# Gate sigmoid moved into the PSUM evacuation, weight-ring slots re-phased, and the expert loop's transposes reassigned to other PSUM banks

A Trainium2 kernel in raw Bass, reviewed for correctness before it was run.

## The reference

~~~python
import math
import jax
import jax.numpy as jnp
from jax import lax
import numpy as np
D_MODEL = 1024
BATCH = 1
SEQ = 256
DEPTH = 1
SSD_EXPAND = 2
SSD_D_INNER = SSD_EXPAND * D_MODEL
SSD_HEAD_DIM = 64
SSD_HEADS = SSD_D_INNER // SSD_HEAD_DIM
SSD_GROUPS = 8
SSD_HEADS_PER_GROUP = SSD_HEADS // SSD_GROUPS
SSD_STATE = 128
SSD_CONV = 5
SSD_CHUNK = 128
SSD_CONV_DIM = SSD_D_INNER + 2 * SSD_GROUPS * SSD_STATE
SSD_NORM_EPS = 1e-5
POOL_WIDTH = D_MODEL
POOL_WINDOWS = (2, 4, 8, 16)
POOL_GROUPS = len(POOL_WINDOWS)
POOL_GROUP_DIM = POOL_WIDTH // POOL_GROUPS
N_BRANCHES = 2
IN_PROJ_SIZES = (SSD_D_INNER, SSD_CONV_DIM, SSD_HEADS, SSD_HEADS, POOL_WIDTH, N_BRANCHES * D_MODEL)
IN_PROJ_DIM = sum(IN_PROJ_SIZES)
MOE_GROUPS = 4
MOE_EXPERTS_PER_GROUP = 8
MOE_EXPERTS = MOE_GROUPS * MOE_EXPERTS_PER_GROUP
MOE_TOP_K = 2
MOE_HIDDEN = 512
DEEPNORM_ALPHA = (2.0 * DEPTH) ** 0.25
DEEPNORM_BETA = (8.0 * DEPTH) ** -0.25
LN_EPS = 1e-5
N_ADA = 6
kernel_name = 'hybrid_bissd_multipool_hmoe_block'
def _layernorm(x):
    xf = x.astype(jnp.float32)
    mu = jnp.mean(xf, axis=-1, keepdims=True)
    var = jnp.mean(jnp.square(xf - mu), axis=-1, keepdims=True)
    return ((xf - mu) * lax.rsqrt(var + LN_EPS)).astype(x.dtype)
def _modulate(x, shift, scale):
    return _layernorm(x) * (1.0 + scale[:, None, :]) + shift[:, None, :]
def _post_ln(v, g, b):
    return _layernorm(v) * g + b
def _split_cols(p, sizes):
    idx = np.cumsum(np.array(sizes))[:-1].tolist()
    return jnp.split(p, idx, axis=-1)
def _dwconv_centred(u, w, b):
    k = w.shape[0]
    pad = k // 2
    out = lax.conv_general_dilated(u, w[:, None, :], window_strides=(1,), padding=[(pad, pad)],
                                   dimension_numbers=('NWC', 'WIO', 'NWC'),
                                   feature_group_count=u.shape[-1])
    return out + b
def _segsum(a):
    t = a.shape[-1]
    cs = jnp.cumsum(a, axis=-1)
    seg = cs[..., :, None] - cs[..., None, :]
    mask = jnp.tril(jnp.ones((t, t), dtype=bool))
    return jnp.where(mask, seg, -jnp.inf)
def _ssd_scan(xh, dt_raw, bm, cm, a_log, dt_bias):
    bsz, seq, g, r, p = xh.shape
    n = bm.shape[-1]
    q = SSD_CHUNK
    nc = seq // q
    dt = jax.nn.softplus(dt_raw.astype(jnp.float32) + dt_bias.astype(jnp.float32)).reshape(bsz, seq, g, r)
    a = -jnp.exp(a_log.astype(jnp.float32)).reshape(g, r)
    da = (dt * a).reshape(bsz, nc, q, g, r)
    xc = (xh * dt[..., None].astype(xh.dtype)).reshape(bsz, nc, q, g, r, p)
    bc = bm.reshape(bsz, nc, q, g, n)
    cc = cm.reshape(bsz, nc, q, g, n)
    a_cs = jnp.cumsum(da, axis=2)
    seg_l = jnp.exp(_segsum(jnp.transpose(da, (0, 3, 4, 1, 2)))).astype(xh.dtype)
    cb = jnp.einsum('bclgn,bcsgn->bgcls', cc, bc)
    scores = cb[:, :, None] * seg_l
    y_diag = jnp.einsum('bgrcls,bcsgrp->bclgrp', scores, xc)
    decay_states = jnp.exp(a_cs[:, :, -1:] - a_cs).astype(xh.dtype)
    states = jnp.einsum('bclgn,bclgrp->bcgrpn', bc, xc * decay_states[..., None])
    chunk_decay = jnp.exp(a_cs[:, :, -1]).astype(xh.dtype)
    def step(h, inp):
        s_c, d_c = inp
        return h * d_c[..., None, None] + s_c, h
    h0 = jnp.zeros((bsz, g, r, p, n), xh.dtype)
    _, h_in = lax.scan(step, h0, (jnp.moveaxis(states, 1, 0), jnp.moveaxis(chunk_decay, 1, 0)))
    h_in = jnp.moveaxis(h_in, 0, 1)
    decay_out = jnp.exp(a_cs).astype(xh.dtype)
    y_off = jnp.einsum('bclgn,bcgrpn->bclgrp', cc, h_in) * decay_out[..., None]
    return (y_diag + y_off).reshape(bsz, seq, g, r, p)
def _ssd_branch(z, xbc, dt_f, dt_b, conv_w, conv_b, a_log_f, a_log_b, dt_bias_f, dt_bias_b, d_skip, norm_g):
    bsz, seq, _ = z.shape
    xbc = jax.nn.silu(_dwconv_centred(xbc, conv_w, conv_b))
    xs, bm, cm = jnp.split(xbc, [SSD_D_INNER, SSD_D_INNER + SSD_GROUPS * SSD_STATE], axis=-1)
    xh = xs.reshape(bsz, seq, SSD_GROUPS, SSD_HEADS_PER_GROUP, SSD_HEAD_DIM)
    bm = bm.reshape(bsz, seq, SSD_GROUPS, SSD_STATE)
    cm = cm.reshape(bsz, seq, SSD_GROUPS, SSD_STATE)
    flip = lambda t: jnp.flip(t, axis=1)
    y_fwd = _ssd_scan(xh, dt_f, bm, cm, a_log_f, dt_bias_f)
    y_bwd = flip(_ssd_scan(flip(xh), flip(dt_b), flip(bm), flip(cm), a_log_b, dt_bias_b))
    y = y_fwd + y_bwd + xh * d_skip.reshape(SSD_GROUPS, SSD_HEADS_PER_GROUP, 1)
    yg = (y.reshape(bsz, seq, SSD_D_INNER) * jax.nn.silu(z)).reshape(bsz, seq, SSD_GROUPS, SSD_D_INNER // SSD_GROUPS)
    yf = yg.astype(jnp.float32)
    yn = yf * lax.rsqrt(jnp.mean(jnp.square(yf), axis=-1, keepdims=True) + SSD_NORM_EPS)
    return yn.reshape(bsz, seq, SSD_D_INNER).astype(z.dtype) * norm_g
def _pool_branch(u, pool_w, pool_scale):
    bsz, seq, _ = u.shape
    ug = u.reshape(bsz, seq, POOL_GROUPS, POOL_GROUP_DIM)
    cs = jnp.pad(jnp.cumsum(ug.astype(jnp.float32), axis=1), ((0, 0), (1, 0), (0, 0), (0, 0)))
    t = jnp.arange(seq)
    outs = []
    for gi, w in enumerate(POOL_WINDOWS):
        lo = jnp.clip(t - w // 2, 0, seq)
        hi = jnp.clip(t + w // 2, 0, seq)
        cg = cs[:, :, gi]
        cnt = (hi - lo).astype(jnp.float32)[None, :, None]
        outs.append((cg[:, hi] - cg[:, lo]) / cnt)
    pooled = jnp.stack(outs, axis=2).astype(u.dtype)
    mixed = jnp.einsum('bsgc,gcd->bsgd', pooled - ug, pool_w)
    return mixed.reshape(bsz, seq, POOL_WIDTH) * pool_scale
def _hier_moe(h, wg, bg, we, be, w_gate, w_up, w_down):
    bsz, seq, d = h.shape
    tok = h.reshape(bsz * seq, d)
    g_prob = jax.nn.softmax((tok @ wg + bg).astype(jnp.float32), axis=-1)
    g_w, g_idx = lax.top_k(g_prob, 1)
    e_logits = (tok @ we + be).astype(jnp.float32).reshape(-1, MOE_GROUPS, MOE_EXPERTS_PER_GROUP)
    e_in = jnp.take_along_axis(e_logits, g_idx[:, :, None], axis=1)[:, 0]
    e_w, e_idx = lax.top_k(jax.nn.softmax(e_in, axis=-1), MOE_TOP_K)
    e_w = e_w / jnp.sum(e_w, axis=-1, keepdims=True)
    weights = g_w * e_w
    expert_ids = g_idx * MOE_EXPERTS_PER_GROUP + e_idx
    combine = jnp.sum(jax.nn.one_hot(expert_ids, MOE_EXPERTS, dtype=jnp.float32) * weights[..., None],
                      axis=1).astype(tok.dtype)
    out = jnp.zeros_like(tok)
    for e in range(MOE_EXPERTS):
        he = jax.nn.silu(tok @ w_gate[e]) * (tok @ w_up[e])
        out = out + combine[:, e:e + 1] * (he @ w_down[e])
    return out.reshape(bsz, seq, d)
def _dt_bias_init(k, shape):
    dt = jnp.exp(jax.random.uniform(k, shape, jnp.float32, minval=math.log(1e-3), maxval=math.log(1e-1)))
    return dt + jnp.log(-jnp.expm1(-dt))
def setup_inputs(seed: int = 0) -> dict:
    key = jax.random.key(seed)
    ks = jax.random.split(key, 30)
    L = DEPTH
    def nrm(k, shape, scale):
        return jax.random.normal(k, shape, jnp.float32) * scale
    return {
        'x': nrm(ks[0], (BATCH, SEQ, D_MODEL), 1.0),
        'c': nrm(ks[1], (BATCH, D_MODEL), 1.0),
        'w_ada': nrm(ks[2], (L, D_MODEL, N_ADA * D_MODEL), 0.5 * D_MODEL ** -0.5),
        'b_ada': nrm(ks[3], (L, N_ADA * D_MODEL), 0.01),
        'w_in': nrm(ks[4], (L, D_MODEL, IN_PROJ_DIM), D_MODEL ** -0.5),
        'conv_w': nrm(ks[5], (L, SSD_CONV, SSD_CONV_DIM), SSD_CONV ** -0.5),
        'conv_b': nrm(ks[6], (L, SSD_CONV_DIM), 0.01),
        'a_log_f': jnp.log(jax.random.uniform(ks[7], (L, SSD_HEADS), jnp.float32, minval=1.0, maxval=16.0)),
        'a_log_b': jnp.log(jax.random.uniform(ks[8], (L, SSD_HEADS), jnp.float32, minval=1.0, maxval=16.0)),
        'dt_bias_f': _dt_bias_init(ks[9], (L, SSD_HEADS)),
        'dt_bias_b': _dt_bias_init(ks[10], (L, SSD_HEADS)),
        'd_skip': 1.0 + nrm(ks[11], (L, SSD_HEADS), 0.1),
        'ssd_norm_g': 1.0 + nrm(ks[12], (L, SSD_D_INNER), 0.1),
        'w_ssd_out': nrm(ks[13], (L, SSD_D_INNER, D_MODEL), SSD_D_INNER ** -0.5),
        'pool_w': nrm(ks[14], (L, POOL_GROUPS, POOL_GROUP_DIM, POOL_GROUP_DIM), POOL_GROUP_DIM ** -0.5),
        'pool_scale': 1.0 + nrm(ks[15], (L, POOL_WIDTH), 0.1),
        'w_pool_out': nrm(ks[16], (L, POOL_WIDTH, D_MODEL), POOL_WIDTH ** -0.5),
        'gate_b': nrm(ks[17], (L, N_BRANCHES * D_MODEL), 0.01),
        'w_o': nrm(ks[18], (L, D_MODEL, D_MODEL), DEEPNORM_BETA * D_MODEL ** -0.5),
        'ln1_g': 1.0 + nrm(ks[19], (L, D_MODEL), 0.1),
        'ln1_b': nrm(ks[20], (L, D_MODEL), 0.01),
        'router_wg': nrm(ks[21], (L, D_MODEL, MOE_GROUPS), D_MODEL ** -0.5),
        'router_bg': nrm(ks[22], (L, MOE_GROUPS), 0.01),
        'router_we': nrm(ks[23], (L, D_MODEL, MOE_EXPERTS), D_MODEL ** -0.5),
        'router_be': nrm(ks[24], (L, MOE_EXPERTS), 0.01),
        'exp_w_gate': nrm(ks[25], (L, MOE_EXPERTS, D_MODEL, MOE_HIDDEN), D_MODEL ** -0.5),
        'exp_w_up': nrm(ks[26], (L, MOE_EXPERTS, D_MODEL, MOE_HIDDEN), D_MODEL ** -0.5),
        'exp_w_down': nrm(ks[27], (L, MOE_EXPERTS, MOE_HIDDEN, D_MODEL), DEEPNORM_BETA * MOE_HIDDEN ** -0.5),
        'ln2_g': 1.0 + nrm(ks[28], (L, D_MODEL), 0.1),
        'ln2_b': nrm(ks[29], (L, D_MODEL), 0.01),
    }
def reference(x, c, w_ada, b_ada, w_in, conv_w, conv_b, a_log_f, a_log_b, dt_bias_f, dt_bias_b, d_skip,
              ssd_norm_g, w_ssd_out, pool_w, pool_scale, w_pool_out, gate_b, w_o, ln1_g, ln1_b,
              router_wg, router_bg, router_we, router_be, exp_w_gate, exp_w_up, exp_w_down, ln2_g, ln2_b):
    for l in range(DEPTH):
        mod = jax.nn.silu(c) @ w_ada[l] + b_ada[l]
        sh1, sc1, g1, sh2, sc2, g2 = jnp.split(mod, N_ADA, axis=-1)
        h = _modulate(x, sh1, sc1)
        z, xbc, dt_f, dt_b, u_pool, gate_logits = _split_cols(h @ w_in[l], IN_PROJ_SIZES)
        y_ssd = _ssd_branch(z, xbc, dt_f, dt_b, conv_w[l], conv_b[l], a_log_f[l], a_log_b[l],
                            dt_bias_f[l], dt_bias_b[l], d_skip[l], ssd_norm_g[l]) @ w_ssd_out[l]
        y_pool = _pool_branch(u_pool, pool_w[l], pool_scale[l]) @ w_pool_out[l]
        g_ssd, g_pool = jnp.split(jax.nn.sigmoid(gate_logits + gate_b[l]), N_BRANCHES, axis=-1)
        mix = (g_ssd * y_ssd + g_pool * y_pool) @ w_o[l]
        x = _post_ln(DEEPNORM_ALPHA * x + g1[:, None, :] * mix, ln1_g[l], ln1_b[l])
        h2 = _modulate(x, sh2, sc2)
        y_moe = _hier_moe(h2, router_wg[l], router_bg[l], router_we[l], router_be[l],
                          exp_w_gate[l], exp_w_up[l], exp_w_down[l])
        x = _post_ln(DEEPNORM_ALPHA * x + g2[:, None, :] * y_moe, ln2_g[l], ln2_b[l])
    return x
_drawn_inputs = setup_inputs
def setup_inputs(seed=0):
    import zlib
    import numpy as np
    out = dict(_drawn_inputs(seed))
    spreads = {}
    factors = {'b_ada': 8.0,
     'conv_b': 8.0,
     'a_log_f': 24.888,
     'a_log_b': 26.4,
     'dt_bias_f': 22.776,
     'dt_bias_b': 22.784,
     'd_skip': 8.0,
     'ssd_norm_g': 6.294,
     'pool_scale': 6.504,
     'gate_b': 23.997,
     'ln1_b': 5.661,
     'router_bg': 42.211,
     'router_be': 54.935,
     'ln2_b': 5.878}
    for name, (base, spread) in spreads.items():
        noise = np.random.default_rng([zlib.crc32(name.encode()), seed]).standard_normal(out[name].shape)
        drawn = base * np.exp(spread * noise) if base else spread * noise
        out[name] = jnp.asarray(drawn.astype(out[name].dtype))
    for name, factor in factors.items():
        out[name] = (out[name] * factor).astype(out[name].dtype)
    return out
~~~

## The kernel before

This version passed the check below.

Parts that the change does not touch are left out, as marked.

~~~python
from contextlib import ExitStack
import numpy as np
import concourse.bass as bass
from concourse import mybir
F32 = mybir.dt.float32
I32 = mybir.dt.int32
F32R = mybir.dt.float32r
ALU = mybir.AluOpType
ACT = mybir.ActivationFunctionType
AX = mybir.AxisListType
P = 128
T = 256
TT = T // P
D = 1024
KD = D // P
DI = 2 * D
NX = DI // P
GROUPS = 8
HPG = 4
HEADS = GROUPS * HPG
HD = 64
TAPS = 5
PAD = TAPS // 2
CH = 128
NC = T // CH
WINDOWS = (2, 4, 8, 16)
WMAX = max(WINDOWS) // 2
EG, EPG = 4, 8
NE = EG * EPG
HID = 512
KH = HID // P
C = 64
NPAIR = NE // 2
PASSES = T // C
ALPHA = 2.0 ** 0.25
EPS = 1e-5
CW = 512
BIG = 1.0e30
# ... lines 39 to 43 left out
CONST_COLS = dict(ident=P, tri_f=P, tri_b=P, strict=P, ones=P, every32=P, slot=PASSES * C, rev4=EG, rev8=EPG,
                  edge=len(WINDOWS) * 2 * WMAX)
PARAM_COLS = dict(conv_w=32 * TAPS, conv_b=32, norm_g=NX, pool_scale=KD, gate_b=2 * KD, b_ada=6 * KD, d_skip=NX,
# ... lines 47 to 53 left out
CONST_AT, CONST_W = columns(CONST_COLS)
PARAM_AT, PARAM_W = columns(PARAM_COLS)
def build(nc, t_in, consts_d, params_d, router_b, out_d):
# ... lines 57 to 60 left out
    cs_d = nc.dram_tensor("cs_scratch", (2 * HEADS, T), F32, kind="Internal").ap()
    with ExitStack() as ctx:
        arena_start = -(-nc.sbuf_base // 32) * 32
        arena = ctx.enter_context(nc.sbuf_tensor("arena", [P, 53200], F32))
        banks = [ctx.enter_context(nc.psum_tensor(f"bank{i}", [P, 512], F32)) for i in range(8)]
        def sem(name):
            return ctx.enter_context(nc.semaphore(name))
        KB = 256
# ... lines 69 to 84 left out
        BT = at(64, GROUPS, T)
        CT = at(72, GROUPS, T)
# ... lines 87 to 96 left out
        UW = T + 2 * WMAX
# ... lines 98 to 105 left out
        CPAD = CH // 2
# ... lines 107 to 156 left out
        PAIR_OF = {"B": 0, "C": 4, "x": 8, "z": 16, "u": 24, "g": 28}
        N_CONV = 16
        POOL_ORDER = (3, 2, 1, 0)
        MIX0, POUT0, SOUT0, WO0, N_PAIRS = 36, 40, 44, 48, 52
        ring_full = [sem(f"ring_full{i}") for i in range(len(ring_kb))]
        moe_full = [sem(f"moe_full{i}") for i in range(8)]
        in_consts, in_params, in_x, in_wdt = sem("in_consts"), sem("in_params"), sem("in_x"), sem("in_wdt")
# ... lines 164 to 167 left out
        ada_partial, ada_sb_ready, ada_full, ada_done = (sem("ada_partial"), sem("ada_sb_ready"), sem("ada_full"),
                                                         sem("ada_done"))
        var_ready, rstd_ready, xhat_ready = sem("var_ready"), sem("rstd_ready"), sem("xhat_ready")
        xt_psum, h_act, h_dve, mod1_ready = sem("xt_psum"), sem("h_act"), sem("h_dve"), sem("mod1_ready")
        dt_psum, dt_act, dt_dve = sem("dt_psum"), sem("dt_act"), sem("dt_dve")
        scan_in, scan_done, dec_done, rows_done, cols_psum, cols_done = (
            sem("scan_in"), sem("scan_done"), sem("dec_done"), sem("rows_done"), sem("cols_psum"), sem("cols_done"))
        pair_ready, pair_act, pair_dve = sem("pair_ready"), sem("pair_act"), sem("pair_dve")
        conv_steps, conv_silu = sem("conv_steps"), sem("conv_silu")
        b_copied, steps_ready = sem("b_copied"), sem("steps_ready")
        ssd_a, tok_copied, cb_masked, cexp_ready, exp_ready = (sem("ssd_a"), sem("tok_copied"), sem("cb_masked"),
                                                               sem("cexp_ready"), sem("exp_ready"))
        x_scaled, c_scaled, scores_ready, states_psum, states_sb, y_psum, y_out = (
            sem("x_scaled"), sem("c_scaled"), sem("scores_ready"), sem("states_psum"), sem("states_sb"),
            sem("y_psum"), sem("y_out"))
        pool_sums, pool_diff, gates_ready, z_silu, yg_ready, sq_ready = (
            sem("pool_sums"), sem("pool_diff"), sem("gates_ready"), sem("z_silu"), sem("yg_ready"), sem("sq_ready"))
        gvar_psum, gvar_sb, grstd_ready, grstd_psum, yn_ready, mix_ready = (
            sem("gvar_psum"), sem("gvar_sb"), sem("grstd_ready"), sem("grstd_psum"), sem("yn_ready"),
            sem("mix_ready"))
        xh2_ready, h2_psum, h2_act, h2_dve, lg_psum, ln_gb_used = (
            sem("xh2_ready"), sem("h2_psum"), sem("h2_act"), sem("h2_dve"), sem("lg_psum"), sem("ln_gb_used"))
        rt_dve, rt_act, mask_ready, rank_psum, rank_ready = (
            sem("rt_dve"), sem("rt_act"), sem("mask_ready"), sem("rank_psum"), sem("rank_ready"))
        sel_weighted, sel_ready, gather_half, xe_ready, gate_psum, up_psum, hs_ready, hm_ready = (
            sem("sel_weighted"), sem("sel_ready"), sem("gather_half"), sem("xe_ready"), sem("gate_psum"),
            sem("up_psum"), sem("hs_ready"), sem("hm_ready"))
        selT_psum, selT_sb, hT_psum, hT_sb, yd_psum, y0_sb, y1_sb, scattered = (
            sem("selT_psum"), sem("selT_sb"), sem("hT_psum"), sem("hT_sb"), sem("yd_psum"), sem("y0_sb"),
            sem("y1_sb"), sem("scattered"))
        so_full, wo_full = [sem(f"so_full{i}") for i in range(2)], [sem(f"wo_full{i}") for i in range(2)]
        conv_first = sem("conv_first")
# ... lines 200 to 208 left out
        pool_chain, act_chain, dve_chain = sem("pool_chain"), sem("act_chain"), sem("dve_chain")
        loads = []
        def cols_of(w, c0, n=2 * P):
            return w[:, c0:c0 + n].rearrange("(k p) n -> p k n", p=P)
        def add_ada(j):
            for i in (2 * j, 2 * j + 1):
                loads.append(("ada", i, cols_of(w_ada, 256 * i), (ada_partial, i + 1)))
        for j in range(4):
            add_ada(j)
        splits = []
        for kind, base, n in (("B", B0, 4), ("C", C0, 4), ("x", XBC0, 8), ("z", Z0, 8), ("u", U0, 4), ("g", G0, 8)):
            for i in range(n):
                splits.append(len(loads))
                loads.append((kind, i, cols_of(w_in, base + 256 * i), (pair_ready, PAIR_OF[kind] + i + 1)))
                if kind in "xz" and i % 2:
                    add_ada(4 + i // 2 + (4 if kind == "z" else 0))
        loads.append(("pool_w", 0, t_in["pool_w"][0].rearrange("g (k p) n -> p (g k) n", p=P), (pair_ready, POUT0)))
        for j in range(4):
            loads.append(("pool_out", j, cols_of(t_in["w_pool_out"][0], 256 * j), (pair_ready, POUT0 + j + 1)))
        index_of = {(k, i): n for n, (k, i, _, _) in enumerate(loads)}
        slot_of = [n % 5 if n <= index_of["g", 0] else n % 3 for n in range(len(loads))]
        turn = [slot_of[:n + 1].count(slot_of[n]) for n in range(len(loads))]
        before = [max((m for m in range(n) if slot_of[m] == slot_of[n]), default=None) for n in range(len(loads))]
        def ring_slot(n):
            return at(ring_kb[slot_of[n]], KD, 2 * P)
        def wait_loaded(eng, n):
            eng.wait_ge(ring_full[slot_of[n]], 16 * turn[n])
        def loaded(eng, key):
            wait_loaded(eng, index_of[key])
            return ring_slot(index_of[key])
        def ssd_out_slot(j):
            return at(so_kb[j % 2], NX, 2 * P)
        def w_o_slot(hf):
            return at(wo_kb[hf], KD, CW)
        def chain(eng, s):
            n = [0]
# ... lines 245 to 252 left out
        def moe_slot(n):
            return at(moe_kb[n % 8], *((KD, CW) if n % 6 < 4 else (KH, D)))
        def moe_loaded(eng, it, q0, m):
            n = 6 * q0 + m
            eng.wait_ge(moe_full[n % 8], 48 * it + 16 * (n // 8 + 1))
            return moe_slot(n)
        def moe_used(eng, it, n):
# ... lines 260 to 264 left out
            else:
                eng.wait_ge(yd_psum, 8 * it + 2 * q0 + 2)
        def all_pairs(eng, body):
            body(0, 0)
# ... lines 269 to 274 left out
        N_STEPS = 2 * (TAPS - 1)
# ... lines 276 to 292 left out
        def _(sp):
            def moe_load(it, n):
                e = 8 * it + 2 * (n // 6)
                sp.dma_start(moe_slot(n), moe_src(e, n % 6)).then_inc(moe_full[n % 8], 16)
            sp.dma_start(params, params_d).then_inc(in_params, 16)
            sp.dma_start(consts, consts_d).then_inc(in_consts, 16)
            for n, (kind, i, src, _) in enumerate(loads):
                if n == 2:
                    sp.dma_start(xtmp, x_tok_d).then_inc(in_x, 16)
                if before[n] is not None:
                    sp.wait_ge(*loads[before[n]][3])
                sp.dma_start(ring_slot(n), src).then_inc(ring_full[slot_of[n]], 16)
                if kind == "pool_out" and i == 1:
                    sp.wait_ge(y_psum, GROUPS)
                    sp.wait_ge(pair_ready, MIX0)
                    for j in range(2):
                        moe_load(0, j)
# ... lines 310 to 314 left out
            moe_load(0, 2)
            sp.wait_ge(pair_ready, SOUT0)
            ssd_out_load(1)
            for hf in range(2):
                sp.dma_start(w_o_slot(hf), cols_of(t_in["w_o"][0], hf * CW, CW)).then_inc(wo_full[hf], 16)
            for j in (2, 3):
                sp.wait_ge(pair_ready, SOUT0 + j - 1)
                ssd_out_load(j)
            sp.wait_ge(pair_ready, SOUT0 + 3)
            for n in (3, 4):
                moe_load(0, n)
            sp.wait_ge(pair_ready, WO0)
            moe_load(0, 5)
            sp.wait_ge(pair_ready, N_PAIRS)
            for n in range(6, 8):
                moe_load(0, n)
# ... lines 331 to 349 left out
        def _(pool):
# ... lines 351 to 376 left out
            def window_sums(o):
                w = POOL_ORDER[o]
                for i in range(2):
                    if o or i:
                        pool.wait_ge(pool_sums, 2 * o + i)
                    lo, hi = 1, UW
                    for s in range(w + 1):
                        n = n_sums[0] % 3
                        n_sums[0] += 1
                        if holds[n] is not None:
                            pool.wait_ge(pool_diff, holds[n] + 1)
                            holds[n] = None
                        if s == 0:
# ... lines 390 to 399 left out
                        else:
                            ins.then_inc(pool_sums, 1)
                            holds[n] = 2 * o + i
            load_decay(0)
# ... lines 404 to 406 left out
            for g in range(GROUPS):
# ... lines 408 to 432 left out
                if g == 5:
                    pool.wait_ge(pair_act, PAIR_OF["g"])
                    pool.wait_ge(ada_full, 12)
                if g >= 5:
# ... lines 437 to 449 left out
        def _(act):
# ... lines 451 to 474 left out
            def leading(m):
                if m < len(splits):
                    n = splits[m]
                    wait_loaded(act, n)
                    if m >= 2:
                        act.wait_ge(*loads[splits[m - 2]][3])
                    act.activation(w_hi[m % 2], ring_slot(n), ACT.Copy).then_inc(w_hi_ready, 1)
            leading(0)
# ... lines 483 to 491 left out
            act.activation(row[4], row[3], ACT.Ln).then_inc(dt_act, 1)
            def copy_pair(p, dst):
                act.wait_ge(pair_ready, p + 1)
                act.activation(dst, banks[p % 3][:, :].rearrange("p (a t) -> p a t", a=2), ACT.Copy)\
                   .then_inc(pair_act, 1)
            def silu_pair(p):
                act.wait_ge(conv_steps, N_STEPS * (p + 1))
                act.activation(conv_dst(p), conv_dst(p), ACT.Silu).then_inc(conv_silu, 1)
            act.wait_ge(zeros_done, 1)
            for p in range(N_CONV):
# ... lines 502 to 504 left out
                leading(p + 2)
                act.wait_ge(pair_act, p + 1)
                for i in range(2):
                    m, a = tile_of(p) + i, PARAM_AT["conv_b"][0] + tile_of(p) + i
# ... lines 509 to 511 left out
                if p == 6:
# ... lines 513 to 515 left out
                    act.activation(row[5][HEADS:2 * HEADS, 0:CH], row[6][HEADS:2 * HEADS, CH:T], ACT.Exp, scale=-1.0,
                                   bias=row[6][HEADS:2 * HEADS, CH:CH + 1]).then_inc(dec_done, 1)
                if p >= 1:
                    silu_pair(p - 1)
# ... lines 520 to 547 left out
            def silu_z(i):
                act.wait_ge(pair_act, PAIR_OF["z"] + 2 * i + 2)
                act.activation(zT[:, 4 * i:4 * i + 4, :], zT[:, 4 * i:4 * i + 4, :], ACT.Silu).then_inc(z_silu, 1)
            def square_y(i):
                act.wait_ge(yg_ready, i + 1)
                act.activation(xT[:, 4 * i:4 * i + 4, :], zT[:, 4 * i:4 * i + 4, :], ACT.Square).then_inc(sq_ready, 1)
            for j in range(10):
                for p in (16 + 2 * j, 17 + 2 * j):
                    if p < PAIR_OF["u"]:
                        t0 = 2 * (p - PAIR_OF["z"])
                        copy_pair(p, zT[:, t0:t0 + 2, :])
                    elif p < PAIR_OF["g"]:
                        t0 = 2 * (p - PAIR_OF["u"])
                        copy_pair(p, uT[:, t0:t0 + 2, WMAX:WMAX + T])
                    else:
                        t0 = 2 * (p - PAIR_OF["g"])
                        copy_pair(p, gT[:, t0:t0 + 2, :])
                    leading(p + 2)
                    if p % 2 == 0 and 1 <= j <= GROUPS:
                        inner_exps(j - 1)
                if j < GROUPS:
                    group_copies(j)
                if 1 <= j <= GROUPS:
                    group_states(j - 1)
                if j < GROUPS:
                    carried_exps(j)
                if 3 <= j <= 6:
                    silu_z(j - 3)
                if 6 <= j <= 8:
                    square_y(j - 6)
            square_y(3)
            act.wait_ge(pair_act, MIX0)
            for k in range(2 * KD):
                a = PARAM_AT["gate_b"][0] + k
                last = act.activation(gT[:, k, :], gT[:, k, :], ACT.Sigmoid, bias=params[:, a:a + 1])
            last.then_inc(gates_ready, 1)
            for o, w in enumerate(POOL_ORDER):
                p = MIX0 + o
                act.wait_ge(pair_ready, p + 1)
                for i in range(2):
                    k = 2 * w + i
                    a = PARAM_AT["pool_scale"][0] + k
                    last = act.activation(uT[:, k, 0:T], banks[p % 3][:, i * T:(i + 1) * T], ACT.Identity,
                                          scale=params[:, a:a + 1])
                last.then_inc(pair_act, 1)
            act.wait_ge(gvar_sb, 1)
            act.activation(rs, vtmp, ACT.Sqrt).then_inc(grstd_ready, 1)
            act.wait_ge(y_out, GROUPS)
            act.dma_start(ln_g, t_in["ln1_g"].to_broadcast([P, D])).then_inc(in_ln, 16)
            act.dma_start(ln_b, t_in["ln1_b"].to_broadcast([P, D])).then_inc(in_ln, 16)
            act.wait_ge(pair_ready, SOUT0)
            act.dma_start(x1, x_tok_d).then_inc(in_resid, 16)
            act.wait_ge(grstd_psum, 1)
# ... lines 601 to 603 left out
            for t in range(TT):
# ... lines 605 to 607 left out
                for k in range(4):
                    last = act.activation(h2T[:, k, t * P:(t + 1) * P], banks[4 + 2 * t][:, k * P:(k + 1) * P],
                                          ACT.Identity, scale=sc2p[:, k:k + 1], bias=modc[:, 3 * KD + k:3 * KD + k + 1])
                last.then_inc(h2_act, 1)
            act.wait_ge(ln_gb_used, 1)
# ... lines 613 to 618 left out
            def gathered(it, q0):
                for half in range(2):
                    act.wait_ge(gather_half, 8 * it + 2 * q0 + half + 1)
                    for i in range(4):
                        k = 4 * half + i
                        last = act.activation(xe[q0 % 2][:, k, :], banks[4 + half][:, i * P:(i + 1) * P], ACT.Identity,
                                              scale=sc2p[:, k:k + 1], bias=modc[:, 3 * KD + k:3 * KD + k + 1])
                    last.then_inc(xe_ready, 1)
            def pair(it, q0):
                act.wait_ge(gate_psum, 4 * it + q0 + 1)
                if q0:
                    act.wait_ge(hm_ready, 4 * it + q0)
                act.activation(hs, banks[6][:, :], ACT.Silu).then_inc(hs_ready, 1)
                if q0 != NPAIR - 1:
# ... lines 633 to 648 left out
        def _(pe):
# ... lines 650 to 690 left out
            def bank_of(p):
                if p >= 3:
                    if p - 3 < POUT0:
                        pe.wait_ge(pair_act, p - 2)
                    else:
                        pe.wait_ge(pair_dve, p - 2 - POUT0)
                return banks[p % 3]
            def project(p, w, k_tiles, src):
                bank = bank_of(p)
                for i in range(2):
                    c0 = i * P
                    for k in range(k_tiles):
                        last = pe.matmul(bank[:, i * T:(i + 1) * T], w[:, k, c0:c0 + P], src(k), start=(k == 0),
                                         stop=(k == k_tiles - 1))
                last.then_inc(pair_ready, 1)
            def project_split(p):
                pe.wait_ge(split_ready, p + 1)
                lo, hi = w_lo[slot_of[splits[p]]], w_hi[p % 2]
                bank = bank_of(p)
                for i in range(2):
                    cs = slice(i * P, (i + 1) * P)
                    for k in range(KD):
                        for n, (a, b) in enumerate(((lo, h_hi), (hi, h_lo), (hi, h_hi))):
                            last = pe.matmul(bank[:, i * T:(i + 1) * T], a[:, k, cs], b[:, k, :],
                                             start=(k == 0 and n == 0), stop=(k == KD - 1 and n == 2))
                last.then_inc(pair_ready, 1)
            def group_a(g):
                pe.wait_ge(conv_silu, PAIR_OF["x"] + g + 1)
# ... lines 719 to 791 left out
            for o, g in enumerate(POOL_ORDER):
                pe.wait_ge(pool_diff, 2 * o + 2)
                project(MIX0 + o, w[:, 2 * g:2 * g + 2, :], 2, lambda k: uT[:, 2 * g + k, WMAX:WMAX + T])
            pe.wait_ge(sq_ready, 4)
            for hh in range(2):
                for i in range(2):
# ... lines 798 to 800 left out
            last.then_inc(gvar_psum, 1)
            pe.wait_ge(pair_act, POUT0)
            for j in range(4):
                w = loaded(pe, ("pool_out", j))
# ... lines 805 to 818 left out
            for t in range(TT):
                for hf in range(2):
# ... lines 821 to 823 left out
                    for k in range(KD):
                        last = pe.matmul(bank[:, :], gT[:, k, t * P:(t + 1) * P], w[:, k, :], start=(k == 0),
                                         stop=(k == KD - 1))
                    last.then_inc(pair_ready, 1)
            def router(t):
                pe.wait_ge(xh2_ready, t + 1)
                for half in range(2):
                    for i in range(4):
                        k = 4 * half + i
                        last = pe.transpose(banks[(4, 6)[t] + half][:, i * P:(i + 1) * P],
                                            xh2[:, t, k * P:(k + 1) * P], ident)
                    last.then_inc(h2_psum, 1)
                pe.wait_ge(in_wr, 48)
# ... lines 837 to 844 left out
                    last = pe.matmul(banks[2 * t + n][:, :], alpha_ident, x1[:, t, n * 512:(n + 1) * 512], start=True,
                                     stop=False, skip_group_check=True)
                last.then_inc(x1_used, 1)
            router(0)
            pe.wait_ge(alpha_ident_ready, 1)
            pe.wait_ge(pair_dve, WO0 + 2 * TT - POUT0)
            start_sums(0)
            router(1)
            start_sums(1)
            pe.wait_ge(mask_ready, 1)
            pe.matmul(banks[5][:, 0:NE], strict, msk[:, 0, :], start=True, stop=True)
            pe.matmul(banks[5][:, NE:2 * NE], ones, msk[:, 0, :], start=True, stop=False)
            pe.matmul(banks[5][:, NE:2 * NE], strict, msk[:, 1, :], start=False, stop=True)
            pe.matmul(banks[5][:, 2 * NE:3 * NE], ones, msk[:, 0, :], start=True, stop=False)
            pe.matmul(banks[5][:, 2 * NE:3 * NE], ones, msk[:, 1, :], start=False, stop=True).then_inc(rank_psum, 1)
            def gather(it, q0):
                pe.wait_ge(sel_ready, 4 * it + q0 + 1)
                for half in range(2):
                    for i in range(4):
                        k = 4 * half + i
                        for t in range(TT):
                            last = pe.matmul(banks[4 + half][:, i * P:(i + 1) * P], xh2[:, t, k * P:(k + 1) * P],
                                             sel[q0 % 2][:, t, :], start=(t == 0), stop=(t == TT - 1))
                    last.then_inc(gather_half, 1)
            gather(0, 0)
            def pair(it, q0):
                q, b = 4 * it + q0, q0 % 2
                pe.wait_ge(xe_ready, 8 * it + 2 * q0 + 2)
                if q0:
                    pe.wait_ge(y0_sb, q)
                for m, bank, done in ((0, banks[6], gate_psum), (2, banks[7], up_psum)):
                    if m == 2 and q0:
                        pe.wait_ge(y1_sb, q)
                    w = [moe_loaded(pe, it, q0, m + e) for e in range(2)]
                    for k in range(KD):
                        for e in range(2):
                            last = pe.matmul(bank[e * C:(e + 1) * C, :], xe[b][:, k, e * C:(e + 1) * C], w[e][:, k, :],
                                             start=(k == 0), stop=(k == KD - 1))
                    last.then_inc(done, 1)
                if q0 != NPAIR - 1:
                    if q0:
                        pe.wait_ge(hT_sb, q)
                        pe.wait_ge(selT_sb, q)
                    gather(it, q0 + 1)
                    pe.wait_ge(xe_ready, 8 * it + 2 * q0 + 4)
                pe.wait_ge(sel_weighted, q + 1)
                for t in range(TT):
                    last = pe.transpose(banks[5][:, t * P:(t + 1) * P], selw[b][:, t, :], ident)
                last.then_inc(selT_psum, 1)
                pe.wait_ge(hm_ready, q + 1)
                for k in range(KH):
                    last = pe.transpose(banks[4][:, k * P:(k + 1) * P], hm[:, k * P:(k + 1) * P], ident)
                last.then_inc(hT_psum, 1)
                pe.wait_ge(hT_sb, q + 1)
                w = [moe_loaded(pe, it, q0, 4 + e) for e in range(2)]
                for n in range(2):
                    for k in range(KH):
                        for e in range(2):
                            last = pe.matmul(banks[6 + n][e * C:(e + 1) * C, :], hTs[:, k, e * C:(e + 1) * C],
                                             w[e][:, k, n * CW:(n + 1) * CW], start=(k == 0), stop=(k == KH - 1))
                    last.then_inc(yd_psum, 1)
                pe.wait_ge(selT_sb, q + 1)
                for n in range(2):
                    pe.wait_ge((y0_sb, y1_sb)[n], q + 1)
                    for t in range(TT):
                        last = pe.matmul(banks[2 * t + n][:, :], selT[b][:, t * P:(t + 1) * P], ysb[b][:, n, :],
                                         start=False, stop=(q0 == NPAIR - 1), skip_group_check=True)
                last.then_inc(scattered, 1)
            all_pairs(pe, pair)
            def further(b, q, n):
                pe.wait_ge(more_sel, 2 * n + 2)
                for k in range(KD):
                    for t in range(TT):
                        last = pe.matmul(banks[4 + k // 4][:, (k % 4) * P:(k % 4 + 1) * P],
                                         xh2[:, t, k * P:(k + 1) * P], sel[0][:, t, :], start=(t == 0),
                                         stop=(t == TT - 1))
                last.then_inc(more_gathered, 1)
# ... lines 922 to 930 left out
                for t in range(TT):
                    pe.transpose(banks[5][:, t * P:(t + 1) * P], selw[0][:, t, :], ident)
                for k in range(KH):
                    last = pe.transpose(banks[4][:, k * P:(k + 1) * P], hm[:, k * P:(k + 1) * P], ident)
                last.then_inc(more_turned, 1)
# ... lines 936 to 948 left out
                last.then_inc(more_free, 1)
            pe.wait_ge(scattered, NPAIR)
            pe.transpose(banks[4][:, 0:P], ident, ident).then_inc(more_free, 1)
            further_passes(pe, further)
        @block.vector
        def _(dve):
# ... lines 955 to 981 left out
            def ada_finish(j):
# ... lines 983 to 991 left out
                a = PARAM_AT["b_ada"][0] + 4 * j
                dve.tensor_tensor(dst, dst, params[:, a:a + 4], ALU.add).then_inc(ada_done, 1)
            for j in range(4):
                if j == 0:
# ... lines 996 to 1105 left out
            def pool_mean(o):
                w = POOL_ORDER[o]
                for i in range(2):
                    n = 2 * w + i
                    dve.wait_ge(pool_sums, 2 * o + i + 1)
                    buf = (sum(2 * (v + 1) for v in POOL_ORDER[:o]) + (i + 1) * (w + 1) - 1) % 3
                    s = psum_buf[buf][:, WMAX:WMAX + T]
# ... lines 1113 to 1116 left out
                    dve.scalar_tensor_tensor(out=u, in0=s, scalar=1.0 / WINDOWS[w], in1=u, op0=ALU.mult,
                                             op1=ALU.subtract).then_inc(pool_diff, 1)
            def gate_y(i):
                dve.wait_ge(y_out, 2 * i + 2)
                dve.wait_ge(z_silu, i + 1)
                dve.tensor_tensor(zT[:, 4 * i:4 * i + 4, :], xT[:, 4 * i:4 * i + 4, :], zT[:, 4 * i:4 * i + 4, :],
                                  ALU.mult).then_inc(yg_ready, 1)
            for j in range(10):
                if j <= 4:
# ... lines 1126 to 1131 left out
                split(N_CONV + 2 * j + 2)
                if 1 <= j <= GROUPS:
                    group_scores(j - 1)
                if j < GROUPS:
                    group_mask(j)
                split(N_CONV + 2 * j + 3)
                if j >= 6:
                    pool_mean(j - 6)
                if j >= 2:
                    group_out(j - 2)
                if j < GROUPS:
                    group_steps(j)
                if 5 <= j <= 7:
                    gate_y(j - 5)
            gate_y(3)
            dve.wait_ge(gates_ready, 1)
            def gate_pool(j):
                p = POUT0 + j
                dve.wait_ge(pair_ready, p + 1)
                g = gT[:, KD + 2 * j:KD + 2 * j + 2, :]
                dve.tensor_tensor(g, banks[p % 3][:, :].rearrange("p (a t) -> p a t", a=2), g,
                                  ALU.mult).then_inc(pair_dve, 1)
            dve.wait_ge(gvar_psum, 1)
            link(dve.tensor_scalar(vtmp, banks[4][:, :].rearrange("p (a t) -> p a t", a=2), 1.0 / 256, EPS, ALU.mult,
                                   ALU.add))
            dve.reciprocal(vtmp, vtmp).then_inc(gvar_sb, 1)
            for j in range(3):
                gate_pool(j)
            dve.wait_ge(grstd_psum, 1)
            for k in range(NX):
                g = k // 2
                a = PARAM_AT["norm_g"][0] + k
                last = dve.scalar_tensor_tensor(out=zT[:, k, :], in0=zT[:, k, :], scalar=params[:, a:a + 1],
                                                in1=banks[(5, 6, 7, 3)[g % 4]][:, (g // 4) * T:(g // 4 + 1) * T],
                                                op0=ALU.mult, op1=ALU.mult)
            last.then_inc(yn_ready, 1)
            gate_pool(3)
            for j in range(4):
                p = SOUT0 + j
                dve.wait_ge(pair_ready, p + 1)
                g = gT[:, 2 * j:2 * j + 2, :]
                dve.tensor_tensor(g, banks[p % 3][:, :].rearrange("p (a t) -> p a t", a=2), g,
                                  ALU.mult).then_inc(pair_dve, 1)
                dve.wait_ge(pair_dve, p - POUT0 + 1)
                dve.tensor_tensor(g, g, gT[:, KD + 2 * j:KD + 2 * j + 2, :], ALU.add).then_inc(mix_ready, 1)
            dve.tensor_scalar(alpha_ident, ident, ALPHA, None, ALU.mult).then_inc(alpha_ident_ready, 1)
            dve.wait_ge(in_ln, 32)
            dve.wait_ge(in_resid, 16)
            for t in range(TT):
                for hf in range(2):
                    p, cs = WO0 + 2 * t + hf, slice(hf * 512, (hf + 1) * 512)
                    dve.wait_ge(pair_ready, p + 1)
                    dve.tensor_tensor(tmp_row[:, cs], banks[p % 3][:, :], grow[:, 0, cs], ALU.mult)\
                       .then_inc(pair_dve, 1)
# ... lines 1186 to 1196 left out
                norm_stats([x1[:, t, 0:512], x1[:, t, 512:D]], 3 + 2 * t)
                normalise(xh2[:, t, :], x1[:, t, :], 3 + 2 * t).then_inc(xh2_ready, 1)
                dve.wait_ge(h2_psum, 2 * t + 2)
                for k in range(4, 8):
# ... lines 1201 to 1272 left out
            def select(it, q0):
                if q0 >= 2:
                    dve.wait_ge(gather_half, 8 * it + 2 * q0 - 2)
                    dve.wait_ge(sel_weighted, 4 * it + q0 - 1)
                dve.tensor_tensor(sel[q0 % 2].rearrange("p t (e j) -> p t e j", e=2),
                                  slot_no[:, 0:C].unsqueeze(1).unsqueeze(1).to_broadcast([P, TT, 2, C]),
                                  rk[:, :, bass.ds(8 * it + 2 * q0, 2)].unsqueeze(3).to_broadcast([P, TT, 2, C]),
                                  ALU.is_equal).then_inc(sel_ready, 1)
            dve.wait_ge(rank_ready, 1)
            select(0, 0)
            select(0, 1)
            def pair(it, q0):
                q, b = 4 * it + q0, q0 % 2
                dve.wait_ge(up_psum, q + 1)
                dve.wait_ge(hs_ready, q + 1)
                if q0:
                    dve.wait_ge(hT_psum, q)
                dve.tensor_tensor(hm, banks[7][:, :], hs, ALU.mult).then_inc(hm_ready, 1)
                dve.wait_ge(selT_psum, q + 1)
                if q0 >= 2:
                    dve.wait_ge(scattered, q - 1)
                dve.tensor_copy(selT[b], banks[5][:, 0:T]).then_inc(selT_sb, 1)
                dve.wait_ge(hT_psum, q + 1)
                if q0:
                    dve.wait_ge(yd_psum, 2 * q)
                dve.tensor_copy(hTs, banks[4][:, :].rearrange("p (k n) -> p k n", k=KH)).then_inc(hT_sb, 1)
                for n, done in enumerate((y0_sb, y1_sb)):
                    dve.wait_ge(yd_psum, 2 * q + n + 1)
                    dve.tensor_tensor(ysb[b][:, n, :], banks[6 + n][:, :], grow[:, 1, n * 512:(n + 1) * 512],
                                      ALU.mult).then_inc(done, 1)
                if q0 < NPAIR - 2:
                    select(it, q0 + 2)
            all_pairs(dve, pair)
            dve.wait_ge(scattered, NPAIR)
            def further(b, q, n):
                dve.wait_ge(more_free, n + 1)
                dve.tensor_tensor(sel[0].rearrange("p t (e j) -> p t e j", e=2),
                                  slot_no[:, bass.ds(b * C, C)].unsqueeze(1).unsqueeze(1).to_broadcast([P, TT, 2, C]),
                                  rk[:, :, bass.ds(2 * q, 2)].unsqueeze(3).to_broadcast([P, TT, 2, C]),
                                  ALU.is_equal).then_inc(more_sel, 1)
                dve.wait_ge(more_sel, 2 * n + 1)
                dve.tensor_tensor(selw[0].rearrange("p t (e j) -> p t e j", e=2),
                                  sel[0].rearrange("p t (e j) -> p t e j", e=2),
                                  comb[:, :, bass.ds(2 * q, 2)].unsqueeze(3).to_broadcast([P, TT, 2, C]),
                                  ALU.mult).then_inc(more_sel, 1)
                dve.wait_ge(more_hs, n + 1)
                dve.tensor_tensor(hm, banks[7][:, :], hs, ALU.mult).then_inc(more_hm, 1)
                dve.wait_ge(more_turned, n + 1)
                dve.tensor_copy(selT[0], banks[5][:, 0:T])
                dve.tensor_copy(hTs, banks[4][:, :].rearrange("p (k n) -> p k n", k=KH)).then_inc(more_turned_sb, 1)
                dve.wait_ge(more_down, n + 1)
                for half in range(2):
                    last = dve.tensor_tensor(ysb[0][:, half, :], banks[6 + half][:, :],
                                             grow[:, 1, half * 512:(half + 1) * 512], ALU.mult)
                last.then_inc(more_ysb, 1)
# ... lines 1328 to 1372 left out
STREAMED = ["x", "w_ada", "b_ada", "w_in", "pool_w", "w_pool_out", "w_ssd_out", "w_o", "ln1_g", "ln1_b", "router_wg",
            "router_we", "exp_w_gate", "exp_w_up", "exp_w_down", "ln2_g", "ln2_b"]
def kernel(**inputs):
# ... lines 1376 to 1383 left out
    t = {k: nc.dram_tensor(f"in_{k}", a.shape, F32, kind="ExternalInput").ap() for k, a in arrays.items()}
    out = nc.dram_tensor("out", inp["x"].shape, F32, kind="ExternalOutput").ap()
# ... lines 1386 to 1389 left out
~~~

## The change

The change removes stalls in two phases. Gate logits go through `ACT.Sigmoid` straight out of PSUM as each projection pair finishes, so the later pass over `gT` and its semaphore disappear. The ring is rotated so that the first load of its three-slot phase starts at slot 0 and need not wait for the load just before it. In the expert loop the `hm` and `selw` transposes move to banks 7 and 6. Banks 4 and 5 then belong to the gather alone, whose two halves fill PE time while other engines work.

~~~diff
--- before.py
+++ after.py
@@ -179,10 +179,10 @@
                                                                sem("cexp_ready"), sem("exp_ready"))
         x_scaled, c_scaled, scores_ready, states_psum, states_sb, y_psum, y_out = (
             sem("x_scaled"), sem("c_scaled"), sem("scores_ready"), sem("states_psum"), sem("states_sb"),
             sem("y_psum"), sem("y_out"))
-        pool_sums, pool_diff, gates_ready, z_silu, yg_ready, sq_ready = (
-            sem("pool_sums"), sem("pool_diff"), sem("gates_ready"), sem("z_silu"), sem("yg_ready"), sem("sq_ready"))
+        pool_sums, pool_diff, z_silu, yg_ready, sq_ready = (
+            sem("pool_sums"), sem("pool_diff"), sem("z_silu"), sem("yg_ready"), sem("sq_ready"))
         gvar_psum, gvar_sb, grstd_ready, grstd_psum, yn_ready, mix_ready = (
             sem("gvar_psum"), sem("gvar_sb"), sem("grstd_ready"), sem("grstd_psum"), sem("yn_ready"),
             sem("mix_ready"))
         xh2_ready, h2_psum, h2_act, h2_dve, lg_psum, ln_gb_used = (
@@ -225,9 +225,10 @@
         loads.append(("pool_w", 0, t_in["pool_w"][0].rearrange("g (k p) n -> p (g k) n", p=P), (pair_ready, POUT0)))
         for j in range(4):
             loads.append(("pool_out", j, cols_of(t_in["w_pool_out"][0], 256 * j), (pair_ready, POUT0 + j + 1)))
         index_of = {(k, i): n for n, (k, i, _, _) in enumerate(loads)}
-        slot_of = [n % 5 if n <= index_of["g", 0] else n % 3 for n in range(len(loads))]
+        first = index_of["g", 1]
+        slot_of = [(n - first) % (5 if n < first else 3) for n in range(len(loads))]
         turn = [slot_of[:n + 1].count(slot_of[n]) for n in range(len(loads))]
         before = [max((m for m in range(n) if slot_of[m] == slot_of[n]), default=None) for n in range(len(loads))]
         def ring_slot(n):
             return at(ring_kb[slot_of[n]], KD, 2 * P)
@@ -560,9 +561,14 @@
                         t0 = 2 * (p - PAIR_OF["u"])
                         copy_pair(p, uT[:, t0:t0 + 2, WMAX:WMAX + T])
                     else:
                         t0 = 2 * (p - PAIR_OF["g"])
-                        copy_pair(p, gT[:, t0:t0 + 2, :])
+                        act.wait_ge(pair_ready, p + 1)
+                        for i in range(2):
+                            a = PARAM_AT["gate_b"][0] + t0 + i
+                            last = act.activation(gT[:, t0 + i, :], banks[p % 3][:, i * T:(i + 1) * T], ACT.Sigmoid,
+                                                  bias=params[:, a:a + 1])
+                        last.then_inc(pair_act, 1)
                     leading(p + 2)
                     if p % 2 == 0 and 1 <= j <= GROUPS:
                         inner_exps(j - 1)
                 if j < GROUPS:
@@ -575,13 +581,8 @@
                     silu_z(j - 3)
                 if 6 <= j <= 8:
                     square_y(j - 6)
             square_y(3)
-            act.wait_ge(pair_act, MIX0)
-            for k in range(2 * KD):
-                a = PARAM_AT["gate_b"][0] + k
-                last = act.activation(gT[:, k, :], gT[:, k, :], ACT.Sigmoid, bias=params[:, a:a + 1])
-            last.then_inc(gates_ready, 1)
             for o, w in enumerate(POOL_ORDER):
                 p = MIX0 + o
                 act.wait_ge(pair_ready, p + 1)
                 for i in range(2):
@@ -856,18 +857,20 @@
             pe.matmul(banks[5][:, NE:2 * NE], ones, msk[:, 0, :], start=True, stop=False)
             pe.matmul(banks[5][:, NE:2 * NE], strict, msk[:, 1, :], start=False, stop=True)
             pe.matmul(banks[5][:, 2 * NE:3 * NE], ones, msk[:, 0, :], start=True, stop=False)
             pe.matmul(banks[5][:, 2 * NE:3 * NE], ones, msk[:, 1, :], start=False, stop=True).then_inc(rank_psum, 1)
-            def gather(it, q0):
+            def gather(it, q0, half):
                 pe.wait_ge(sel_ready, 4 * it + q0 + 1)
-                for half in range(2):
-                    for i in range(4):
-                        k = 4 * half + i
-                        for t in range(TT):
-                            last = pe.matmul(banks[4 + half][:, i * P:(i + 1) * P], xh2[:, t, k * P:(k + 1) * P],
-                                             sel[q0 % 2][:, t, :], start=(t == 0), stop=(t == TT - 1))
-                    last.then_inc(gather_half, 1)
-            gather(0, 0)
+                if q0:
+                    pe.wait_ge(xe_ready, 8 * it + 2 * q0 + half - 1)
+                for i in range(4):
+                    k = 4 * half + i
+                    for t in range(TT):
+                        last = pe.matmul(banks[4 + half][:, i * P:(i + 1) * P], xh2[:, t, k * P:(k + 1) * P],
+                                         sel[q0 % 2][:, t, :], start=(t == 0), stop=(t == TT - 1))
+                last.then_inc(gather_half, 1)
+            for half in range(2):
+                gather(0, 0, half)
             def pair(it, q0):
                 q, b = 4 * it + q0, q0 % 2
                 pe.wait_ge(xe_ready, 8 * it + 2 * q0 + 2)
                 if q0:
@@ -881,30 +884,28 @@
                             last = pe.matmul(bank[e * C:(e + 1) * C, :], xe[b][:, k, e * C:(e + 1) * C], w[e][:, k, :],
                                              start=(k == 0), stop=(k == KD - 1))
                     last.then_inc(done, 1)
                 if q0 != NPAIR - 1:
-                    if q0:
-                        pe.wait_ge(hT_sb, q)
-                        pe.wait_ge(selT_sb, q)
-                    gather(it, q0 + 1)
-                    pe.wait_ge(xe_ready, 8 * it + 2 * q0 + 4)
+                    gather(it, q0 + 1, 0)
+                pe.wait_ge(hm_ready, q + 1)
+                for k in range(KH):
+                    last = pe.transpose(banks[7][:, k * P:(k + 1) * P], hm[:, k * P:(k + 1) * P], ident)
+                last.then_inc(hT_psum, 1)
                 pe.wait_ge(sel_weighted, q + 1)
                 for t in range(TT):
-                    last = pe.transpose(banks[5][:, t * P:(t + 1) * P], selw[b][:, t, :], ident)
+                    last = pe.transpose(banks[6][:, t * P:(t + 1) * P], selw[b][:, t, :], ident)
                 last.then_inc(selT_psum, 1)
-                pe.wait_ge(hm_ready, q + 1)
-                for k in range(KH):
-                    last = pe.transpose(banks[4][:, k * P:(k + 1) * P], hm[:, k * P:(k + 1) * P], ident)
-                last.then_inc(hT_psum, 1)
+                if q0 != NPAIR - 1:
+                    gather(it, q0 + 1, 1)
                 pe.wait_ge(hT_sb, q + 1)
+                pe.wait_ge(selT_sb, q + 1)
                 w = [moe_loaded(pe, it, q0, 4 + e) for e in range(2)]
                 for n in range(2):
                     for k in range(KH):
                         for e in range(2):
                             last = pe.matmul(banks[6 + n][e * C:(e + 1) * C, :], hTs[:, k, e * C:(e + 1) * C],
                                              w[e][:, k, n * CW:(n + 1) * CW], start=(k == 0), stop=(k == KH - 1))
                     last.then_inc(yd_psum, 1)
-                pe.wait_ge(selT_sb, q + 1)
                 for n in range(2):
                     pe.wait_ge((y0_sb, y1_sb)[n], q + 1)
                     for t in range(TT):
                         last = pe.matmul(banks[2 * t + n][:, :], selT[b][:, t * P:(t + 1) * P], ysb[b][:, n, :],
@@ -1143,9 +1144,9 @@
                     group_steps(j)
                 if 5 <= j <= 7:
                     gate_y(j - 5)
             gate_y(3)
-            dve.wait_ge(gates_ready, 1)
+            dve.wait_ge(pair_act, MIX0)
             def gate_pool(j):
                 p = POUT0 + j
                 dve.wait_ge(pair_ready, p + 1)
                 g = gT[:, KD + 2 * j:KD + 2 * j + 2, :]
@@ -1287,16 +1288,16 @@
                 dve.wait_ge(hs_ready, q + 1)
                 if q0:
                     dve.wait_ge(hT_psum, q)
                 dve.tensor_tensor(hm, banks[7][:, :], hs, ALU.mult).then_inc(hm_ready, 1)
+                dve.wait_ge(hT_psum, q + 1)
+                if q0:
+                    dve.wait_ge(yd_psum, 2 * q)
+                dve.tensor_copy(hTs, banks[7][:, :].rearrange("p (k n) -> p k n", k=KH)).then_inc(hT_sb, 1)
                 dve.wait_ge(selT_psum, q + 1)
                 if q0 >= 2:
                     dve.wait_ge(scattered, q - 1)
-                dve.tensor_copy(selT[b], banks[5][:, 0:T]).then_inc(selT_sb, 1)
-                dve.wait_ge(hT_psum, q + 1)
-                if q0:
-                    dve.wait_ge(yd_psum, 2 * q)
-                dve.tensor_copy(hTs, banks[4][:, :].rearrange("p (k n) -> p k n", k=KH)).then_inc(hT_sb, 1)
+                dve.tensor_copy(selT[b], banks[6][:, 0:T]).then_inc(selT_sb, 1)
                 for n, done in enumerate((y0_sb, y1_sb)):
                     dve.wait_ge(yd_psum, 2 * q + n + 1)
                     dve.tensor_tensor(ysb[b][:, n, :], banks[6 + n][:, :], grow[:, 1, n * 512:(n + 1) * 512],
                                       ALU.mult).then_inc(done, 1)
~~~

## The check

The check is the build for the chip, then a run in the instruction-level simulator with its race detector on. The run must end, and the outputs must be finite and agree with the reference within bounds. The ways it can end:

A. it passes
B. a data race: two accesses to the same memory (SBUF, PSUM or DRAM) that nothing orders, a PSUM bank conflict among them
C. a semaphore race: a wait that different increments can meet, or an increment or clear that is not ordered with a wait and can change what the wait sees
D. deadlock or hang: instructions wait on each other for ever, whether the build finds the cycle, the simulator stops, or the run times out
E. NaN or inf turns up in an output or on the way
F. wrong values: finite, but they differ from the reference by more than the check allows
G. a read of memory that was never written or still holds another tile's data, or an access out of bounds
H. the build refuses the kernel: no space, an operand or instruction that the hardware rules do not allow, or a check of the builder such as low-precision accumulation
I. the chip stops the program with an error

## The review, before the run

**Ring slots (least trusted, because `ring_kb` and the overlays are not shown).** The loads number 8 ada, 4 B, 4 C, 16 for x with ada, 16 for z with ada, 4 u, 8 g, `pool_w` and 4 `pool_out`. So g0 is n=52 and `first` is 53.
- Below 53 the slot is (n+2)%5, so `before[n]` is n-5, as it was.
- n=53, 54, 55 take slots 0, 1, 2, last held by n=48, 49, 50. Their waits are `pair_ready` 25, 26, 27.
- From 56 on, `before[n]` is n-3. `turn` and `before` are derived from `slot_of`. Each refill waits until the earlier load is consumed, so one `ring_full` semaphore never has two loads in flight. That is the condition the Trainium skill's "DMA: Bandwidth & Descriptors" sets.
- Slots 3 and 4 now end with u3 (n=51) and g0 (n=52), formerly u0 and u1. Whatever reuses them must follow pair 28.
- The likely tenant is `gT`: 16 tiles of 1 KiB, exactly two 8 KiB slots. Its first write follows `act.wait_ge(pair_ready, p + 1)` with p=28, so both loads have been consumed.
- If Pool's window buffers lay there, `pool.wait_ge(pair_act, PAIR_OF["g"])` (28) would be too early for g0. The adjacent `ada_full` wait suggests they overlay ada storage instead.
- MoE loads 0 and 1 wait for `pair_ready` 36. MoE load 2 depends on a wait not shown.

**Gates.**
- The bias column `gate_b + t0 + i` covers 0..15, matching the `gT` tile index.
- One `pair_act` increment per pair remains, on the second activation, so `bank_of` counts are unchanged.
- DVE's `wait_ge(pair_act, MIX0)` (36) covers all sixteen sigmoids. Both shown uses of `gates_ready` are gone.
- The values are the same as copy followed by sigmoid.

**Expert loop, pair q (`it`=0).**
- Bank 7: up matmul, DVE product, `hm_ready` q+1, `hm` transposes, DVE copy, `hT_sb` q+1, down matmul. Every step is waited on.
- Bank 6: gate matmul, ACT Silu, `hs_ready`, DVE product, `hm_ready`, `selw` transposes, DVE copy, `selT_sb` q+1, down matmul. The ACT read is ordered before the transpose through DVE. `selT_sb` is now waited on before the down matmul, as it must be.
- Banks 4 and 5: gather(q+1, half) waits `xe_ready` 2q+1+half, ACT's last read of that bank. PE already holds 2q+2 from the top of the pair. DVE no longer reads these banks in this loop, so dropping the old `hT_sb`/`selT_sb` waits is sound.
- Next pair: gate needs `y0_sb` and up needs `y1_sb`, unchanged.
- Concurrent engines are on different banks: DVE on 7 while PE fills 6, DVE on 6 while PE fills 5, ACT on 4 while PE fills 5. This meets the bank-by-quadrant rule in the Trainium skill's "PSUM — Partial Sum Buffer".

**SBUF reuse.** `hTs` waits `yd_psum` 2q. `selT[b]` and `ysb[b]` wait `scattered` q-1. `hm` waits `hT_psum` q. `sel` still waits both gather halves (`gather_half` 2q-2 in `select`) and the weighting.

**Deadlock.**
- gather(q+1) needs `sel_ready` q+2, issued at the end of DVE pair q-1 or before the loop.
- Half 1 now follows `hm_ready` and `sel_weighted`. ACT issues Silu before it can reach the next gathered halves, so `hm_ready` can arrive.
- Weighting appears to be on Pool. If ACT did it after `gathered`, there would be a cycle; `select`'s wait on `sel_weighted` and the rest of ACT's structure argue against that.
- DVE takes `hT_psum` then `selT_psum`, the order in which PE produces them.

**Tail.** The `more_free` transpose writes bank 4 after `xe_ready` 32. `further` keeps banks 4 and 5, whose last readers PE has already waited for.

**Accumulation.** Transposes and gathers are closed groups in banks 4–7. The open sums stay in banks 0–3.

Chances: A 80%, B 9%, C 2%, D 4%, E 1%, F 2%, G 1%, H 1%, I 0%.
Forecast: A

## The result

The version passed the check.

## Which parts matter

Each of these was run through the same check:

- the change without its part at lines 183 to 184 (from `pool_sums, pool_diff, gates_ready, z_silu, yg_ready, sq_ready = (`) of the kernel before: passed the check
- the change without its part at lines 1291 to 1298 (from `dve.wait_ge(selT_psum, q + 1)`) of the kernel before: failed with a data race ("PsumBankConflict: PSUM bank conflict (core 0): DVE READ(bank5) and the earlier PE WRITE(bank5) both use PSUM bank 5, partitions 0-31, and nothing orders them: the earlier instruction is PE instruction #2632 and engine DVE is only synchronized with PE instructions through #2624. Two engines may not access one 2048-byte PSUM bank within the same 32-partition quadrant at the same time, reads included and whether or not their bytes overlap (here partitions 0-127 on PE and 0-127 on DVE): the bank is one single-ported RAM per partition and the hardware does no")

## Why

The version passed. Two runs with a part left out bear on why.

**The DVE part of the expert loop is needed.** Without it, DVE still ran `dve.tensor_copy(selT[b], banks[5][:, 0:T])` after `dve.wait_ge(selT_psum, q + 1)`. On PE the new order raises `selT_psum` with the `selw` transposes into `banks[6]`. PE then goes straight to `gather(it, q0 + 1, 1)`, which writes bank 5 and does not wait for that copy. The tool reported "DVE READ(bank5) and the earlier PE WRITE(bank5)" with nothing ordering them. That DVE code would also have read banks that no longer hold the transposes. The run does not show this, because the race is what it reports.

With the part in place, DVE reads only banks 6 and 7 in this loop. That is why `gather(it, q0 + 1, 1)` can stand ahead of PE's wait for `selT_sb` q+1; the old PE waits on `hT_sb` and `selT_sb` before the gather asked only for q, which PE had already waited for in the pair before.

**Banks 4 and 5.** PE writes the gather and ACT reads it. For pair q (`it` = 0), the gather for q+1 waits for `xe_ready` 2q+1 or 2q+2. The wait at the top of `pair` already holds PE to 2q+2, so ACT has finished with both banks. The dropped wait for `8 * it + 2 * q0 + 4` kept the transposes from overwriting gathered values, and the transposes no longer use these banks.

**Bank 7.** The order is up matmul, DVE product, `hm_ready`, `hm` transposes, `hT_psum`, DVE copy, `hT_sb`, down matmul. Each link has its wait.

**Bank 6.** ACT's Silu read precedes the DVE product through `hs_ready`. The product precedes PE through `pe.wait_ge(hm_ready, q + 1)`, which stands before the `selw` transposes. The DVE copy then precedes the down matmul through `pe.wait_ge(selT_sb, q + 1)`, now placed ahead of that matmul. DVE copies `hTs` first and `selT` second, so `hT_sb` alone would not cover the read of bank 6. Leaving the `selT_sb` wait in its old place after the down matmul should give the same kind of bank conflict (not run).

**Ring.** `index_of["g", 1]` is 53: 8 ada, 8 for B and C, 16 each for x and z with their ada loads, 4 u, then g0 at 52. Loads 53, 54 and 55 take slots 0, 1 and 2, last held by 48, 49 and 50. Before the change, load 53 went to slot 2, which load 52 had just taken. `turn` and `before` are computed from `slot_of`, so waits and counts follow the new phase. A formula that changed the slots without those two lists would break it (not run).

**Gates.** `last.then_inc(pair_act, 1)` still adds one per pair, so `bank_of` counts stay right. `dve.wait_ge(pair_act, MIX0)` asks for 36, which is reached only after all eight g pairs. One increment per activation would have released banks and DVE early (not run).

**The declaration** of `gates_ready` is inert: keeping it also passed.

The evidence does not settle the ring or gate parts one by one, since no run without them is shown. The arena overlays of slots 3 and 4, now last held by u3 and g0, lie in lines left out. Only the two runs that passed with the new slots speak for them. Whether the `further` passes ran is not shown, and no timing is shown.

## On a chip

No chip run is shown, so neither the speed nor the result on silicon is settled. The gates now interleave `ACT.Sigmoid` with `ACT.Silu` and `ACT.Square` and, to judge by the names of `inner_exps` and `carried_exps`, whose bodies are left out, with `ACT.Exp`. The Trainium skill's "ScalarE: Activation LUTs" says that functions are loaded in sets, that each switch to a different set costs about 2.7 µs, and that a function missing from the active set gives wrong values without a fault unless the compiler's load is in place.

## The review in hindsight

The forecast was right. The deciding step was in the expert loop: "DVE no longer reads these banks in this loop, so dropping the old `hT_sb`/`selT_sb` waits is sound." The run without the DVE part bears on its premise, that DVE no longer reads these banks: with DVE still reading bank 5, the check stops on a race there, with the gather that now comes before PE's wait for `selT_sb` q+1.

The review followed banks 6 and 7 link by link, ACT's read of bank 6 included. It also saw that `selT_sb` must now come before the down matmul.

It placed the least trust in the ring slots. Its load count and slot arithmetic hold up against the printed code. Its placing of `gT` over slots 3 and 4 was offered as likely only, and no run tests it. No real flaw shows. The one run that failed points to the bank reassignment as a place where a half-made change breaks.

## What to carry to other kernels

When a change moves a PSUM intermediate to another bank, move the writer and every reader together. Then ask of each removed wait which engine's read it protected and whether that engine still touches the bank. Here a reader left on the old bank became a bank conflict as soon as the writer's next use of that bank no longer waited for it. A leftover semaphore declaration that nothing uses did no harm.
